# A change to a kernel

A Trainium2 kernel in Tile. Each change is traced through the code before it is run; then its result is given, and at the end why.

## The inputs

From the reference program:

~~~python
D_MODEL = 1024
BATCH = 1
SEQ = 512
DEPTH = 2
GRID_W = 64
CTX_LEN = 256
N_MOD = 9
ATTN_HEAD_DIM = 64
ATTN_WIDTH = D_MODEL // 2
ATTN_HEADS = ATTN_WIDTH // ATTN_HEAD_DIM
RWKV_HEAD_DIM = 64
RWKV_WIDTH = D_MODEL - ATTN_WIDTH
RWKV_HEADS = RWKV_WIDTH // RWKV_HEAD_DIM
NA_ROWS = 8
NA_COLS = 16
DECAY_LORA = 64
ICLR_LORA = 64
GATE_LORA = 128
D_FF = ((8 * D_MODEL // 3 + 127) // 128) * 128
RWKV_IN = 3 * RWKV_WIDTH + DECAY_LORA + ICLR_LORA + GATE_LORA
D_IN = 3 * ATTN_WIDTH + RWKV_IN
RWKV_SPLITS = (RWKV_WIDTH, 2 * RWKV_WIDTH, 3 * RWKV_WIDTH,
               3 * RWKV_WIDTH + DECAY_LORA, 3 * RWKV_WIDTH + DECAY_LORA + ICLR_LORA)
ATTN_SCALE = ATTN_HEAD_DIM ** -0.5
RMS_EPS = 1e-6
LNX_EPS = 64e-5
L2_EPS = 1e-24
NEG_INF = -1e30
kernel_name = 'hybrid_na_rwkv7_macaron_dit'
_drawn_inputs = setup_inputs
def setup_inputs(seed: int = 0) -> dict:
    key = jax.random.key(seed)
    ks = jax.random.split(key, 25)
    L, D, f32 = DEPTH, D_MODEL, jnp.float32
    def nrm(k, shape, scale):
        return scale * jax.random.normal(k, shape, f32)
    def uni(k, shape, lo, hi):
        return jax.random.uniform(k, shape, f32, lo, hi)
    return {
        'x': nrm(ks[0], (BATCH, SEQ, D), 1.0),
        'c': nrm(ks[1], (BATCH, D), 1.0),
        'ctx': nrm(ks[2], (BATCH, CTX_LEN, D), 1.0),
        'c_ctx': nrm(ks[3], (D,), 1.0),
        'w_mod': nrm(ks[4], (L, D, N_MOD * D), 0.5 * D ** -0.5),
        'b_mod': nrm(ks[5], (L, N_MOD * D), 0.02),
        'norm_gain': 1.0 + nrm(ks[6], (L, 3, D), 0.05),
        'ffn_up': nrm(ks[7], (L, 2, D, 2 * D_FF), D ** -0.5),
        'ffn_down': nrm(ks[8], (L, 2, D_FF, D), D_FF ** -0.5),
        'w_in': nrm(ks[9], (L, D, D_IN), D ** -0.5),
        'q_gain': 1.0 + nrm(ks[10], (L, ATTN_HEAD_DIM), 0.05),
        'k_gain': 1.0 + nrm(ks[11], (L, ATTN_HEAD_DIM), 0.05),
        'na_bias': nrm(ks[12], (L, ATTN_HEADS, 2 * NA_ROWS - 1, 2 * NA_COLS - 1), 0.1),
        'shift_mu': uni(ks[13], (L, RWKV_IN), 0.0, 1.0),
        'decay_w0': uni(ks[14], (L, 2, RWKV_WIDTH), -6.0, -1.0),
        'decay_w2': nrm(ks[15], (L, 2, DECAY_LORA, RWKV_WIDTH), 0.5 * DECAY_LORA ** -0.5),
        'iclr_a0': nrm(ks[16], (L, 2, RWKV_WIDTH), 0.1),
        'iclr_a2': nrm(ks[17], (L, 2, ICLR_LORA, RWKV_WIDTH), ICLR_LORA ** -0.5),
        'gate_g2': nrm(ks[18], (L, GATE_LORA, RWKV_WIDTH), GATE_LORA ** -0.5),
        'key_k': 0.85 + nrm(ks[19], (L, RWKV_WIDTH), 0.05),
        'key_a': 1.0 + nrm(ks[20], (L, RWKV_WIDTH), 0.05),
        'bonus_u': nrm(ks[21], (L, RWKV_HEADS, RWKV_HEAD_DIM), 0.1),
        'lnx_gain': 1.0 + nrm(ks[22], (L, RWKV_WIDTH), 0.05),
        'lnx_bias': nrm(ks[23], (L, RWKV_WIDTH), 0.02),
        'w_out': nrm(ks[24], (L, D, D), D ** -0.5),
    }
def setup_inputs(seed=0):
    import zlib
    import numpy as np
    out = dict(_drawn_inputs(seed))
    spreads = {}
    factors = {'q_gain': 8.0,
     'k_gain': 8.0,
     'na_bias': 8.0,
     'decay_w2': 7.621,
     'iclr_a0': 8.0,
     'key_k': 3.01,
     'key_a': 3.043,
     'lnx_gain': 6.746,
     'lnx_bias': 8.0}
    for name, (base, spread) in spreads.items():
        noise = np.random.default_rng([zlib.crc32(name.encode()), seed]).standard_normal(out[name].shape)
        drawn = base * np.exp(spread * noise) if base else spread * noise
        out[name] = jnp.asarray(drawn.astype(out[name].dtype))
    for name, factor in factors.items():
        out[name] = (out[name] * factor).astype(out[name].dtype)
    return out
~~~

## The kernel

This version passes the check below. Parts that the changes do not touch are left out, as marked.

~~~python
from contextlib import ExitStack
import numpy as np
import concourse.bass as bass
import concourse.tile as tile
from concourse import mybir
from concourse._compat import with_exitstack
F32 = mybir.dt.float32
F32R = mybir.dt.float32r
AF = mybir.ActivationFunctionType
ALU = mybir.AluOpType
AX = mybir.AxisListType
PSUM = bass.MemoryType.PSUM
DRAM = bass.MemoryType.DRAM
L, D, NL, NC, GW = 2, 1024, 512, 256, 64
T = NL + NC
KD = D // 128
NF = 22
FGROUPS = tuple((f, f + 2) for f in range(0, NF - 4, 2)) + ((NF - 4, NF),)
XW = T + 2
XH = T // 2 + 2
LAT, CTX = slice(0, NL), slice(NL, T)
XLAT, XCTX = slice(0, NL), slice(NL + 2, XW)
H, HD, NP = 8, 64, 4
NG = NP // 2
CH, NCK = 32, T // 32
DC = float(np.exp(-0.5))
C_ID, C_MEAN, C_B64, C_J, C_MG, C_RST, C_BO2, C_EPS = (
    0, 128, 130, 258, 386, 450, 706, 708)
NCONST = 712
V_MU, V_W0, V_A0, V_KK, V_KA, V_BU, V_LG, V_LB, V_QG, V_KG, V_NG, V_BM = (
    0, 14, 22, 30, 34, 38, 42, 46, 50, 51, 52, 76)
NVEC = 76 + 72
B_S, B_O, B_U, SW = slice(0, 64), slice(64, 96), slice(96, 128), 2048
SR, VR, UR = (slice(0, 64), slice(64, 128)), (slice(64, 96), slice(0, 32)), (slice(96, 128), slice(32, 64))
def rev(ap):
    a = [list(x) for x in ap.ap]
    s, n = a[-1]
    return bass.AP(tensor=ap.tensor, offset=ap.offset + s * (n - 1), ap=a[:-1] + [[-s, n]])
def free_ap(ap, dims, offset=0):
    return bass.AP(tensor=ap.tensor, offset=ap.offset + offset, ap=[list(ap.ap[0])] + [list(d) for d in dims])
TAGS = dict(x=(2 * XH, 6), r=(2 * XH, 10), g3=(772, 3), z=(2 * XH, 3), k=(4 * XH, 2), sp=(520, 8), ob=(512, 4), ro=(256, 5),
            st=(SW, 8), w2=(512, 4), wr=(512, 3), q4=(1024, 3))
PARTS = ("st",) * 3 + ("k",) * 2 + ("sp",) * 8 + ("ob",) * 4 + ("q4",) + ("z",) * 2 + ("x",) * 6 + ("r",) * 2
BANKS = dict(g=2, ch=1, co=1, p=2, a=2)
OUTS = (0, 2, 4, 6)
E = dict(g=(10.4, 1.0), q=(12.35, 1.0), a=(2.7, 3.2), b=(3.25, 10.0), s=(4.09, 30.0), ap=(0.45, 1.43), c=(0.1, 5.5), o=(0.18, 0.83), m=(0.1, 2.25))
def drive(tc, *streams):
    now, live, first = 0.0, [[0.0, g, rank] for rank, g in streams], tc.cur_priority
    prio = {rank: first + rank * 200000 for rank, _ in streams}
    while live:
        for s in live:
            if s[0] > now:
                continue
            tc.cur_priority = prio[s[2]]
            step = next(s[1], "end")
            prio[s[2]] = tc.cur_priority
            if step == "end":
                live.remove(s)
                break
            if step is not None:
                s[0] = max(now + step[0], now + step[1])
                now += step[0]
                break
        else:
            now = max(now + 0.2, min((s[0] for s in live if s[0] > now), default=0.0))
    tc.cur_priority = max(prio.values())
def interleave(gen, filler):
    for n, _ in enumerate(gen):
        for _ in range(5 if n < 2 else 1):
            next(filler, None)
    for _ in filler:
        pass
QUADS = [slice(32 * q, 32 * q + 32) for q in range(4)]
HALVES = [slice(0, 64), slice(64, 128)]
class Net:
    def __init__(self, ctx, tc, a):
        self.tc, self.nc, self.a = tc, tc.nc, a
        nc = self.nc
        g = lambda name, bufs, **kw: ctx.enter_context(tc.tile_pool(name=name, bufs=bufs, **kw))
        self.cp = g("cp", 1)
        self.wp = g("wp", 2)
        self.pp = g("pp", 1, space=PSUM)
        self.dp = g("dp", 1, space=DRAM)
        self.consts = self.cp.tile([128, NCONST], F32, name="consts")
        nc.sync.dma_start(out=self.consts, in_=a["consts"])
        self.vecs = []
        for l in range(L):
            v = self.cp.tile([128, NVEC], F32, name=f"vecs{l}")
            nc.sync.dma_start(out=v, in_=a["vecs"][l])
            self.vecs.append(v)
        self.cs = self.cp.tile([128, KD, 32], F32, name="cs")
        c_raw = self.t("x", "c_raw", 256).rearrange("p (k c) -> p k c", c=32)
        nc.sync.dma_start(out=c_raw, in_=a["cvec"])
        nc.scalar.activation(self.cs, c_raw, AF.Silu)
        self.mods = [self.cp.tile([128, 9, KD, 2], F32, name=f"mods{l}") for l in range(L)]
        self.gs = {}
        self.mus, self.qg = [], []
        for l in range(L):
            t = self.cp.tile([128, 1], F32, name=f"qg{l}")
            nc.vector.tensor_scalar(t, self.vec(l, V_QG), HD ** -0.5, None, ALU.mult)
            self.qg.append(t)
            t = self.cp.tile([128, 28], F32, name=f"mus{l}")
            mu = self.vecs[l][:, V_MU:V_MU + 14]
            nc.vector.tensor_scalar(t[:, 0:14], mu, -1.0, 1.0, ALU.mult, ALU.add)
            nc.vector.tensor_scalar(t[:, 14:28], mu, 0.5, None, ALU.mult)
            self.mus.append(t)
    def t(self, tag, name, n=None, dt=F32):
        size, bufs = TAGS[tag]
        return self.wp.tile([128, n or size], dt, name=name, tag=tag, bufs=bufs)
    def small(self, name, shape, bufs=4):
        return self.wp.tile(shape, F32, name=name, bufs=bufs)
    def bank(self, tag, name, shape=(128, 512)):
        return self.pp.tile(list(shape), F32, name=name, tag=tag, bufs=BANKS[tag])
    def c(self, start, n=128):
        return self.consts[:, start:start + n]
    def eps(self, i):
        return self.consts[:, C_EPS + i:C_EPS + i + 1]
    def vec(self, l, i):
        return self.vecs[l][:, i:i + 1]
    def tt(self, out, a, b, op, eng=None):
        (eng or self.nc.vector).tensor_tensor(out=out, in0=a, in1=b, op=op)
    def stt(self, out, a, s, b, op0, op1):
        self.nc.vector.scalar_tensor_tensor(out=out, in0=a, scalar=s, in1=b, op0=op0, op1=op1)
    def act(self, out, in_, f, **kw):
        self.nc.scalar.activation(out, in_, f, **kw)
    def mod(self, l, i, tag, cols, bank):
        nc = self.nc
        ps = self.bank(bank, "modps", (128, 256))
        step = max(D, cols)
        for c0 in range(0, KD * D, step):
            ws = []
            for c in range(c0, c0 + step, cols):
                w = self.t(tag, "wmod", cols)
                nc.sync.dma_start(out=w, in_=self.a["w_mod"][l, i, :, c:c + cols])
                ws += [(c + g, w[:, g:g + 256]) for g in range(0, cols, 256)]
            yield E["m"]
            for c, w in ws:
                kt, q = c // D, c % D // 8
                nc.tensor.matmul(ps[q:q + 32], lhsT=self.cs[:, kt], rhs=w, start=kt == 0, stop=kt == KD - 1)
        sb = self.t("ro", "modsb", 256)
        nc.vector.tensor_copy(sb, ps)
        pt = self.bank(bank, "modpt", (128, 256))
        for h in range(2):
            nc.tensor.transpose(pt[:, 128 * h:128 * h + 128], sb[:, 128 * h:128 * h + 128], self.c(C_ID))
        src = pt.rearrange("p (h g q) -> p g h q", h=2, g=4)[:, :, :, 0:2]
        bm = self.vecs[l][:, V_BM + 8 * i:V_BM + 8 * i + 8]
        dst = self.mods[l][:, i]
        self.tt(dst.rearrange("p (g h) s -> p g h s", h=2), src, free_ap(bm, [[2, 4], [1, 2], [0, 2]]), ALU.add)
        s = i // 3
        if i % 3 == 1:
            gt = self.cp.tile([128, KD, 2], F32, name=f"gs{l}_{s}")
            ng = self.vecs[l][:, V_NG + 8 * s:V_NG + 8 * s + 8]
            self.stt(gt, dst, 1.0, free_ap(ng, [[1, KD], [0, 2]]), ALU.add, ALU.mult)
            self.gs[l, s] = gt
        if i in (2, 8):
            nc.vector.tensor_scalar(dst, dst, 0.5, None, ALU.mult)
    def split(self, src, hi, lo, scale=None):
        if scale is None:
            self.act(hi, src, AF.Copy)
            self.tt(lo, src, hi.bitcast(F32), ALU.subtract)
        else:
            self.act(hi, src, AF.Copy, scale=scale)
            self.stt(lo, src, scale, hi.bitcast(F32), ALU.mult, ALU.subtract)
    def prep_begin(self, l, s, ctx):
        if s != 1:
            self.raw = self.up_weights(l, s // 2, 0)
            self.parts = self.operand_parts()
        self.xh, self.xl, self.bs = {}, {}, [[] for _ in range(7)]
        self.prep_key, self.prep_ctx = (l, s), ctx
    def squares(self, kt):
        x, w = self.x[kt], T if self.prep_ctx else NL
        if kt == 0:
            self.acc = self.t("z", "acc", T)
            self.act(self.acc[:, 0:w], x[:, 0:w], AF.Square)
        else:
            sq = self.t("g3", "sq", T)
            self.act(sq[:, 0:w], x[:, 0:w], AF.Square)
            self.tt(self.acc[:, 0:w], self.acc[:, 0:w], sq[:, 0:w], ALU.add)
    def prep(self, kt):
        if kt < 4:
            xh, xl = [self.t("r" if kt == 3 else "x", f"x{n}{kt}", XW, F32R) for n in "hl"]
        else:
            t = self.t("st", f"x2{kt}", 2 * XW, F32R)
            xh, xl = t[:, 0:XW], t[:, XW:2 * XW]
        self.xh[kt], self.xl[kt] = xh, xl
        l, s = self.prep_key
        gs, x = self.gs[l, s], self.x[kt]
        for xs, hs, j in ((LAT, XLAT, 0), (CTX, XCTX, 1)):
            self.split(x[:, xs], xh[:, hs], xl[:, hs], gs[:, kt, j:j + 1])
        self.split(self.mods[l][:, 3 * s, kt], xh[:, NL:NL + 2], xl[:, NL:NL + 2])
        self.squares(kt)
    def operand_parts(self):
        for tag in PARTS:
            t = self.t(tag, "b", dt=F32R)
            for o in range(0, TAGS[tag][0] - XH + 1, XH):
                yield t[:, o:o + XH]
    @staticmethod
    def half(ctx):
        return XH if ctx else NL // 2 + 2
    def prep_wino(self, kt, tag="g3"):
        l, s = self.prep_key
        h = self.half(self.prep_ctx)
        x0, x1 = [self.t(tag, f"xs{i}", 2 * XH) for i in range(2)]
        for k, t in ((kt, x0), (kt + 4, x1)):
            for xs, j in ((LAT, 0), (CTX, 1))[:2 if self.prep_ctx else 1]:
                self.act(t[:, xs], self.x[k][:, xs], AF.Copy, scale=self.gs[l, s][:, k, j:j + 1])
            self.act(t[:, 2 * h - 4:2 * h].rearrange("p (a c) -> p a c", a=2), free_ap(self.mods[l][:, 3 * s, k], [[0, 2], [1, 2]]), AF.Copy)
        a, b = slice(0, h), slice(h, 2 * h)
        def part(i, src):
            hi, lo = next(self.parts)[:, 0:h], next(self.parts)[:, 0:h]
            self.split(src, hi, lo)
            self.bs[i].append((hi, lo))
        part(0, x0[:, a])
        part(1, x1[:, a])
        self.tt(x0[:, a], x0[:, b], x0[:, a], ALU.subtract, self.nc.gpsimd)
        self.tt(x0[:, b], x1[:, b], x0[:, b], ALU.subtract, self.nc.gpsimd)
        part(5, x1[:, b])
        self.tt(x1[:, b], x1[:, b], x0[:, a], ALU.subtract, self.nc.gpsimd)
        part(2, x1[:, b])
        part(3, x0[:, b])
        part(4, x0[:, a])
        self.tt(x1[:, a], x1[:, b], x1[:, a], ALU.subtract)
        part(6, x1[:, a])
        self.squares(kt)
        self.squares(kt + 4)
    def prep_end(self):
        nc = self.nc
        w = T if self.prep_ctx else NL
        nt = w // 128
        ps = self.bank("a", "ssps", (128, nt, 2))
        for t in range(nt):
            nc.tensor.matmul(ps[:, t, :], lhsT=self.acc[:, 128 * t:128 * t + 128], rhs=self.c(C_MEAN, 2),
                             start=True, stop=True)
        sd = self.small("sd", [128, nt], 2)
        self.act(sd, ps[:, :, 0], AF.Sqrt, bias=self.eps(0))
        rs = self.small("rs", [128, nt], 2)
        nc.vector.reciprocal(rs, sd)
        self.rstd = self.t("z", "rstd", XW)
        xctx, n = (XCTX, NL) if self.prep_key[1] == 1 else (CTX, w)
        for t0, hs in ((0, XLAT), (4, xctx))[:2 if self.prep_ctx else 1]:
            pb = self.bank("a", "rsps")
            for t in range((hs.stop - hs.start) // 128):
                nc.tensor.matmul(pb[:, 128 * t:128 * t + 128], lhsT=rs[:, t0 + t:t0 + t + 1].to_broadcast([128, 128]),
                                 rhs=self.c(C_ID), start=True, stop=True)
            self.act(self.rstd[:, hs], pb[:, 0:hs.stop - hs.start], AF.Copy)
        nc.vector.memset(self.rstd[:, n:n + 2], 1.0)
    def weight(self, src):
        lo, raw, hi = self.t("w2", "wlo", dt=F32R), self.t("wr", "wraw"), self.t("w2", "whi", dt=F32R)
        self.nc.sync.dma_start(out=raw.rearrange("p (a b c) -> p a b c", a=src.shape[1], c=128) if len(src.shape) == 4 else
                               raw.rearrange("p (k c) -> p k c", k=4), in_=src)
        self.split(raw, hi, lo)
        return [(hi[:, c:c + 128], lo[:, c:c + 128]) for c in range(0, 512, 128)]
    def product(self, w, xh, xl, segs, banks="g"):
        nc = self.nc
        nk = len(w)
        for i, (c0, c1) in enumerate(segs):
            ps = self.bank(banks[i % len(banks)], "mm")[:, 0:c1 - c0]
            for k, (hi, lo) in enumerate(w):
                for n, (wt, xt) in enumerate(((hi, xh), (hi, xl), (lo, xh))):
                    nc.tensor.matmul(ps, lhsT=wt, rhs=xt[k][:, c0:c1], start=k == 0 and n == 0, stop=k == nk - 1 and n == 2)
            yield c0, c1, ps
    def project(self, src, ctx, name):
        segs = ((0, 512), (512, XW)) if ctx else ((0, 256), (256, NL + 2))
        t = self.t("g3", name, XW)
        for c0, c1, ps in self.product(self.weight(src[:, 0:4]) + self.weight(src[:, 4:8]), self.xh, self.xl, segs):
            self.tt(t[:, c0:c1], ps, self.rstd[:, c0:c1], ALU.mult)
        return t
    def streams(self, ctx):
        return ((XLAT, LAT, NL), (XCTX, CTX, NL + 1))[:2 if ctx else 1]
    def up_weights(self, l, j, f):
        raw = self.t("st", "raw").rearrange("p (g n) -> p g n", g=4)
        self.nc.sync.dma_start(out=raw.rearrange("p g n -> p (g n)"), in_=self.a["ffn_up"][l, j, f])
        return raw
    def up(self, raw, ctx, hh, hl):
        nc = self.nc
        h = self.half(ctx)
        a, b = slice(0, h), slice(h, 2 * h)
        t1, t2 = self.t("g3", "up_g", 2 * XH), self.t("g3", "up_u", 2 * XH)
        a11, a12, a21, a22 = [raw[:, i] for i in range(4)]
        s1, s2 = self.t("wr", "s1"), self.t("wr", "s2")
        sub, pool = ALU.subtract, nc.gpsimd
        n = [0]
        def product(i, w):
# ... lines 284 to 291 left out
            for k in range(4):
                c = slice(128 * k, 128 * k + 128)
                for m, (wt, xt) in enumerate(((hi, 0), (hi, 1), (lo, 0))):
                    nc.tensor.matmul(ps, lhsT=wt[:, c], rhs=self.bs[i][k][xt], start=k == 0 and m == 0, stop=k == 3 and m == 2)
            return ps
        w, e = 2 * h - 4, 2 * h - 2
        parts = ((LAT, w), (CTX, w + 1))[:2 if ctx else 1]
        def gated(hs):
            for xs, c in parts:
                xs = slice(max(xs.start, hs.start), min(xs.stop, hs.stop))
                if xs.start < xs.stop:
                    self.stt(t2[:, xs], t2[:, xs], t2[:, c:c + 1], t1[:, xs], ALU.add, ALU.mult)
            self.split(t2[:, hs], hh[:, hs], hl[:, hs])
# ... lines 305 to 317 left out
        p = product(4, s1)
        self.tt(t1[:, b], t1[:, b], p, ALU.add)
        self.tt(t2[:, b], t2[:, a], p, ALU.add)
        self.tt(t2[:, h:e], t2[:, h:e], self.rstd[:, h:e], ALU.mult)
        p = product(5, a12)
        self.tt(t1[:, b], t1[:, b], p, ALU.add)
        self.tt(t1[:, h:e], t1[:, h:e], self.rstd[:, h:e], ALU.mult)
        for xs, c in parts:
            self.act(t1[:, xs], t1[:, xs], AF.Silu, bias=t1[:, c:c + 1])
        gated(slice(h, w))
        p = product(6, a22)
        self.tt(t2[:, a], t2[:, a], p, sub)
        self.tt(t2[:, a], t2[:, a], self.rstd[:, a], ALU.mult)
        gated(a)
    def ffn(self, l, j, ctx, after):
        s = 2 * j
        self.prep_end()
        raw = self.raw
        for f0, f1 in FGROUPS:
            hh, hl = [], []
            for f in range(f0, f1):
                now = raw
                if f + 1 < NF:
                    raw = self.up_weights(l, j, f + 1)
                h2 = self.t("st", "h2", 2 * T, F32R)
                hh.append(h2[:, 0:T])
                hl.append(h2[:, T:2 * T])
                self.up(now, ctx, hh[-1], hl[-1])
                yield
            last = f1 == NF
            yield from self.accumulate(self.a["ffn_down"][l, j], f0, f1 - f0, hh, hl, ctx, self.mods[l][:, 3 * s + 2], after if last else lambda m: None, "gp")
    def accumulate(self, src, k0, n, hh, hl, ctx, gate, after, banks="g"):
        nc = self.nc
        segs = ((0, 512), (512, T)) if ctx else ((0, 256), (256, 512))
        for m in range(4):
            if n == 2:
                w = self.weight(src[m, :, :, k0:k0 + 2])
# ... lines 355 to 360 left out
            yield
    def residual(self, product, m, gate):
        for c0, c1, ps in product:
            j = c0 // NL
            xs = self.x[m][:, c0:c1]
            self.stt(xs, ps, gate[:, m, j:j + 1], xs, ALU.mult, ALU.add)
    def head_rms(self, sq, nt, mean, tag, bank):
        nc = self.nc
        ps = self.bank(bank, "hss", (128, nt, 2))
        for t in range(nt):
            nc.tensor.matmul(ps[:, t, :], lhsT=sq[:, 128 * t:128 * t + 128], rhs=self.c(C_BO2, 2), start=True, stop=True)
        sd = self.small("hsd" + bank, [128, nt, 2])
        if mean:
            self.act(sd, ps, AF.Sqrt, scale=1.0 / HD, bias=self.eps(0))
        else:
            nc.vector.tensor_scalar(sd, ps, 1e-24, None, ALU.max)
            self.act(sd, sd, AF.Sqrt)
        nc.vector.reciprocal(sd, sd)
        rs = self.t(tag, "hrs", 128 * nt)
        nc.vector.tensor_scalar(rs.rearrange("p (t c) -> p t c", c=64), free_ap(sd, [[1, 2 * nt], [0, 64]]), 1.0, None, ALU.mult)
        out = []
        for t0 in range(0, nt, 4):
            pb = self.bank(bank, "hrb")
            for t in range(t0, min(t0 + 4, nt)):
                nc.tensor.matmul(pb[:, 128 * (t - t0):128 * (t - t0) + 128], lhsT=rs[:, 128 * t:128 * t + 128], rhs=self.c(C_ID), start=True, stop=True)
            out.append(pb)
        return out
    def qkv(self, l, p, last):
        nc = self.nc
        for u in range(3):
            ctx = not (last and u == 0)
            t = self.project(self.a["w_in"][l, 4 * u + p], ctx, "pin")
            q = self.t("g3", "qkv"[u], T)
            moves = [(q[:, LAT], t[:, XLAT], NL)] + ([(q[:, CTX], t[:, XCTX], NL + 1)] if ctx else [])
            if u == 0:
                moves[0] = (q[:, LAT].rearrange("p (b i c) -> p i b c", b=4, c=16),
                            t[:, XLAT].rearrange("p (i b c) -> p i b c", b=4, c=16), NL)
            elif u == 2:
                tv = t[:, XLAT].rearrange("p (r c) -> p r c", c=GW)
                moves[0:1] = [(q[:, 0:384].rearrange("p (g r c) -> p r g c", g=3, r=8),
                               tv[:, :, 8:56].rearrange("p r (g c) -> p r g c", g=3), NL),
                              (q[:, 384:448].rearrange("p (r c) -> p r c", r=8), tv[:, :, 0:8], NL),
                              (q[:, 448:512].rearrange("p (r c) -> p r c", r=8), tv[:, :, 56:64], NL)]
            for dst, src, b in moves:
                self.act(dst, src, AF.Identity, bias=t[:, b:b + 1])
            if u < 2:
                w = T if ctx else NL
                sq = self.t("g3", "sqh", T)
                self.act(sq[:, 0:w], q[:, 0:w], AF.Square)
                g = self.qg[l] if u == 0 else self.vec(l, V_KG)
                for pb, ds in zip(self.head_rms(sq, w // 128, True, "g3", "a"), (LAT, CTX)):
                    self.stt(q[:, ds], q[:, ds], g, pb[:, 0:ds.stop - ds.start], ALU.mult, ALU.mult)
            if u == 2:
                t = self.t("g3", "vt", T)
                self.transposed_tiles(t, q)
                q = t
            nc.sync.dma_start(out=self.qkd[p, u][:, 0:T if ctx else NL], in_=q[:, 0:T if ctx else NL])
            yield E["q"]
    def transposed_tiles(self, out, src):
        for t0, t1 in ((0, 512), (512, T)):
            pt = self.bank("a", "vtps")
            for t in range(t0, t1, 128):
                self.nc.tensor.transpose(pt[:, t - t0:t - t0 + 128], src[:, t:t + 128], self.c(C_ID))
            self.act(out[:, t0:t1], pt[:, 0:t1 - t0], AF.Copy)
    KEYS = (((8, 16, 1, 0), (0, 8, 2, 24)), ((8, 16, 2, 16),), ((24, 16, 2, 16),), ((40, 16, 1, 0), (56, 8, 2, -24)))
    KG = (((0, 0), (3, 0)), ((0, 0), (1, 0)), ((1, 0), (2, 0)), ((2, 0), (3, 64)))
    def attention(self, l, p, last):
        nc = self.nc
        qk = []
        for u in range(3):
            w = NL if last and u == 0 else T
            t = self.t("x", "qkv"[u] + "t", T)
            nc.sync.dma_start(out=t[:, 0:w], in_=self.qkd[p, u][:, 0:w])
# ... lines 434 to 439 left out
        def slots(b):
            full = slice(0, 128)
            if b > 3:
                return [(4, full, 0), (5, full, 128)]
            (g0, _), (g1, k1) = self.KG[b]
            return [(4, full, 256), (5, full, 384), (g0, full, 0), (g1, slice(k1, k1 + 64) if g1 == 3 else full, 128)]
        def scores(b, e):
# ... lines 447 to 455 left out
            y = (0, 1, 1, 2)[b]
            if y not in nab:
                t = self.t("x", "nab", T).rearrange("p (e c) -> p e c", e=3)
                nc.sync.dma_start(out=t[:, 0:2], in_=self.a["nab"][l, p, y])
# ... lines 460 to 464 left out
            for c0, n, g, step in self.KEYS[b]:
                nc.tensor.matmul(ps[:, o:o + 8 * n * g], lhsT=lq,
                                 rhs=free_ap(k[rows, c0:c0 + 1], [[step, g], [GW, 8], [1, n]]), start=True, stop=True)
                o += 8 * n * g
            nc.tensor.matmul(ps[:, 256:512], lhsT=lq, rhs=k[rows, CTX], start=True, stop=True)
            sb = self.t("w2", "sc", 512)
            nc.vector.tensor_tensor_reduce(out=sb.rearrange("p (a c) -> p a c", a=2),
                                           in0=ps.rearrange("p (a c) -> p a c", a=2),
                                           in1=free_ap(nab[y][:, e], [[256 * (2 - e), 2], [1, 256]]), scale=-1.0,
                                           scalar=3.0e38, op0=ALU.add, op1=ALU.min, accum_out=nm)
            self.softmax(sb, sb, -1.0, nm)
            return sb
        def transposed(b, sb):
            sl = slots(b)
            pt = self.bank("a", "pt", (128, 128 * len(sl)))
            for s, (_, ks, j) in enumerate(sl):
                n = ks.stop - ks.start
                if ks.start:
                    nc.tensor.matmul(pt[ks, 128 * s:128 * s + 128], lhsT=sb[:, j:j + n], rhs=self.c(C_ID), start=True, stop=True)
                else:
                    nc.tensor.transpose(pt[ks, 128 * s:128 * s + 128], sb[:, j:j + n], self.c(C_ID))
            pb = self.t("wr", "pb", 128 * len(sl))
            if ks != slice(0, 128):
                self.act(pb[:, 0:384], pt[:, 0:384], AF.Copy)
                self.act(pb[ks, 384:512], pt[ks, 384:512], AF.Copy)
            else:
                self.act(pb, pt, AF.Copy)
            return pb
        lag = 2
        for n in range(len(units) + lag):
# ... lines 495 to 511 left out
        nc.sync.dma_start(out=self.yd[p][:, 0:NL if last else T], in_=out[:, 0:NL if last else T])
        self.done[p] = True
    def softmax(self, out, in_, sign, nm):
        nc = self.nc
        sm = self.small("sm", [128, 1])
        self.act(out, in_, AF.Exp, scale=sign, bias=nm, accum_out=sm)
        rc = self.small("rc", [128, 1])
        nc.vector.reciprocal(rc, sm)
        nc.vector.tensor_scalar(out, out, rc, None, ALU.mult)
    def shifted(self, l, m, ctx):
        nc = self.nc
        t = self.project(self.a["w_in"][l, 12 + m], ctx, "pin")
        pad = self.t("g3", "pad", T + 4)
        lo = 0 if ctx else NC + 1
        nc.gpsimd.memset(free_ap(pad[:, lo:lo + 1], [[NC + 1 if ctx else NL + 1, 2]]), 0.0)
        nc.gpsimd.memset(pad[:, T + 2:T + 3], 0.0)
        if ctx:
            self.act(pad[:, 1:1 + NC], t[:, XCTX], AF.Identity, bias=t[:, NL + 1:NL + 2])
        self.act(pad[:, NC + 2:NC + 2 + NL], t[:, XLAT], AF.Identity, bias=t[:, NL:NL + 1])
        out = self.t("g3", "sh", T)
        mu = self.mus[l][:, m:m + 1], self.mus[l][:, 14 + m:15 + m]
        for o0, o1, b in ((0, NC, 0), (NC, T, NC + 1))[0 if ctx else 1:]:
# ... lines 534 to 540 left out
    def low_rank_inputs(self, l, last):
# ... lines 542 to 547 left out
        yield E["g"]
        t = self.shifted(l, 13, not last)
        o = NC if last else 0
        sg = self.t("z", "sg", T)
# ... lines 552 to 555 left out
    def rkv(self, l, p, last):
        nc = self.nc
        blocks = lambda t: t.rearrange("p (b t) -> p b t", t=256)
        for u in range(3):
            ctx = not (last and u == 0)
            t = self.shifted(l, 4 * u + p, ctx)
            if u < 2:
                b = 0 if ctx else 1
                nc.sync.dma_start(out=self.rkvd[p, b:3, :, u].rearrange("b p t -> p b t"), in_=blocks(t[:, 256 * b:T]))
            else:
                nc.sync.dma_start(out=self.vt[p], in_=t[:, 0:T])
                self.values_by_tokens(p, t)
            if u == 1:
                kk = self.t("g3", "kk", T)
                self.act(kk, t[:, 0:T], AF.Square, scale=self.vec(l, V_KK + p))
                for i, pb in enumerate(self.head_rms(kk, 6, False, "g3", "a")):
                    n = (512, 256)[i]
                    sl = slice(512 * i, 512 * i + n)
                    self.stt(kk[:, sl], t[:, sl], self.rv[:, 28 + p:29 + p], pb[:, 0:n], ALU.mult, ALU.mult)
                nc.sync.dma_start(out=self.rkvd[p, :, :, 2].rearrange("b p t -> p b t"), in_=blocks(kk))
            yield E["g"]
    def rwkv_setup(self, l):
        nc = self.nc
        x0, x1 = [self.t("k", f"k{i}") for i in range(2)]
        nc.gpsimd.memset(x0[:, 0:1536], 0.0)
        nc.gpsimd.memset(x1[:, 0:1536], 0.0)
        self.xs = [t[:, o:o + 512].rearrange("p (e n v) -> p e n v", e=2, n=4) for t, o in ((x0, 0), (x1, 0), (x0, 512), (x0, 1024))]
        self.tinv = x1[:, 512:1536]
        nc.gpsimd.memset(free_ap(self.tinv, [[33, 32]]), 1.0)
        v = self.cp.tile([128, 32], F32, name="rv")
        vv = self.vecs[l]
        nc.vector.tensor_scalar(v[:, 0:8], vv[:, V_W0:V_W0 + 8], 0.5, None, ALU.mult)
        nc.vector.tensor_scalar(v[:, 8:16], vv[:, V_A0:V_A0 + 8], -0.5, None, ALU.mult)
        nc.vector.tensor_scalar(v[:, 16:20], vv[:, V_KA:V_KA + 4], -1.0, 2.0, ALU.mult, ALU.add)
        nc.gpsimd.tensor_scalar(v[:, 20:24], vv[:, V_KA:V_KA + 4], -0.5, None, ALU.mult)
        nc.gpsimd.tensor_scalar(v[:, 24:28], vv[:, V_KA:V_KA + 4], -1.0, None, ALU.mult)
        nc.gpsimd.tensor_scalar(v[:, 28:32], vv[:, V_KK:V_KK + 4], -1.0, None, ALU.mult)
        self.rv = v
    @staticmethod
    def span(b, d):
        n = (0, 512, 256)[b] if d else 256 * b
        return slice(n, n + 256)
# ... lines 598 to 659 left out
    @staticmethod
    def block(st, e, d, c):
        o = 1024 * e + 512 * d + 128 * c
        return st[:, o:o + 128]
    @staticmethod
    def blocks(st, e, d):
        o = 1024 * e + 512 * d
        return st[:, o:o + 512].rearrange("p (c m) -> p c m", c=4)
    def rwkv_block(self, l, p, b, emit, ltd, g):
# ... lines 669 to 673 left out
        lora = self.wp.tile([128, 2, 128], F32, name="lora", bufs=2)
# ... lines 675 to 750 left out
    def free_stage(self, p, u):
        n = 12 * (p // 2) + 4 * (u // 2) + 2 * (p % 2) + u % 2
        if n >= 4 and not self.qkv_done[NP - 1]:
            return False
        n -= TAGS["st"][1]
        return n < 0 or self.chained[n // 12] > 2 * (n % 12 // 4) + n % 2
    def rwkv_solve(self, g, b):
# ... lines 758 to 774 left out
        py = self.bank("p", "py", (128, 32, 16))
# ... lines 776 to 783 left out
        for u, _, rows in units:
# ... lines 785 to 787 left out
        for y in range(2):
            for u in (2 * b, 2 * b + 1):
                nc.gpsimd.memset(free_ap(g["stage"][y, u][UR[1]], [[128, 8], [1, 32]], 1024 + 96), 0.0)
        return tt
    def rwkv_chain(self, l, i, last):
        nc = self.nc
        yield from self.until(lambda: self.groups[i] is not None and self.groups[i]["applied"])
        g = self.groups[i]
        for e, rows in enumerate(SR):
# ... lines 797 to 799 left out
        for u in range(6):
            emit = not (last and u < 2)
            yield from self.until(lambda: g["applied"] > u)
            bl = lambda y, e, d, c: self.block(g["stage"][y, u], e, d, c)
            heads = [(y, d, 2 * y + d) for y in range(2) for d in range(2)]
            if emit:
# ... lines 806 to 834 left out
        for y in range(2):
            self.done[NP + 2 * i + y] = True
    def rwkv_values(self, i, j):
        for e in range(2):
            self.nc.sync.dma_start(out=self.xs[j % 4][VR[e], e], in_=self.vd[i, j, e])
    def values_by_tokens(self, p, v):
        nc = self.nc
        vf, vb = [self.t("r", f"v{d}", T).rearrange("p (k c) -> p k c", k=6) for d in range(2)]
        for k0, k1 in ((0, 4), (4, 6)):
            ps = self.bank("p", "vt", (128, k1 - k0, 128))
            for k in range(k0, k1):
                nc.tensor.transpose(ps[:, k - k0], v[:, 128 * k:128 * k + 128], self.c(C_ID))
            self.act(vf[:, k0:k1], ps, AF.Copy)
        for i0, i1 in ((0, 4), (4, 6)):
# ... lines 849 to 858 left out
    def rwkv_read(self, l, i, u, of, ob):
        nc = self.nc
        sl = slice(128 * u, 128 * u + 128)
        bv = self.t("ro", "bv").rearrange("p (y t) -> p y t", y=2)
        for y in range(2):
            nc.sync.dma_start(out=bv[:, y], in_=self.bvd[2 * i + y][:, sl])
        pj = self.bank("a", "pj", (128, 2, 2, 64))
        both = lambda t, d: t.rearrange("p e (y d) v -> p e y d v", d=2)[:, :, :, d]
        nc.tensor.matmul(pj, lhsT=self.c(C_J), rhs=both(ob, 1), start=True, stop=True)
        o = self.t("ro", "o").rearrange("p (y e v) -> p y e v", y=2, e=2)
        self.tt(o.rearrange("p y e v -> p e y v"), both(of, 0), pj, ALU.add)
        o4 = o.rearrange("p y e v -> p (y e) v")
        st = self.small("rst", [128, 2, 4])
        nc.vector.tensor_reduce(out=st[:, 0], in_=o4, axis=AX.X, op=ALU.add)
        nc.gpsimd.tensor_scalar(st[:, 0], st[:, 0], 1.0 / 64, None, ALU.mult)
        self.tt(o4, o4, free_ap(st[:, 0], [[1, 4], [0, 64]]), ALU.subtract, self.nc.gpsimd)
        sq = self.t("ro", "osq").rearrange("p (n v) -> p n v", n=4)
        self.act(sq, o4, AF.Square)
        nc.vector.tensor_reduce(out=st[:, 1], in_=sq, axis=AX.X, op=ALU.add)
        self.act(st[:, 1], st[:, 1], AF.Sqrt, scale=1.0 / 64, bias=self.eps(2))
        nc.vector.reciprocal(st[:, 1], st[:, 1])
        self.tt(o4, o4, free_ap(st[:, 1], [[1, 4], [0, 64]]), ALU.mult, self.nc.gpsimd)
        pt = self.bank("a", "pt2", (128, 2, 128))
        yt = self.t("ro", "ry").rearrange("p (y t) -> p y t", y=2)
        for y in range(2):
            nc.tensor.transpose(pt[:, y], o[:, y].rearrange("p e v -> p (e v)"), self.c(C_ID))
            self.act(yt[:, y], pt[:, y], AF.Identity, scale=self.vec(l, V_LG + 2 * i + y), bias=self.vec(l, V_LB + 2 * i + y))
        self.tt(yt, yt, bv, ALU.add, nc.gpsimd)
        gg = self.t("ro", "gg")
        nc.sync.dma_start(out=gg, in_=self.a["gg2"][l][:, 256 * i:256 * i + 256])
        pg = self.bank("a", "pg", (128, 2, 128))
# ... lines 890 to 893 left out
        for y in range(2):
            nc.sync.dma_start(out=self.yd[NP + 2 * i + y][:, n:n + 128], in_=yt[:, y])
    def mix_out(self, l, ctx, k0, n, tag, after):
        w = T if ctx else NL
        hh, hl = [], []
        for k in range(k0, k0 + n):
            t = self.t("z", "yl", T)
            self.nc.sync.dma_start(out=t[:, 0:w], in_=self.yd[k][:, 0:w])
            h2 = [self.t(tag, "o2", T, F32R) for _ in range(2)] if tag == "x" else self.t(tag, "o2", 2 * T, F32R).rearrange("p (a t) -> a p t", a=2)
            hh.append(h2[0])
            hl.append(h2[1])
            self.split(t[:, 0:w], hh[-1][:, 0:w], hl[-1][:, 0:w])
        for _ in self.accumulate(self.a["w_out"][l], k0, n, hh, hl, ctx, self.mods[l][:, 5], after):
            yield E["o"]
    def spill(self, kt):
        self.nc.sync.dma_start(out=self.xd[kt], in_=self.x[kt])
    def reload(self):
        self.x = [self.t("r", f"x{k}", T) for k in range(KD)]
        for k in range(KD):
            self.nc.sync.dma_start(out=self.x[k], in_=self.xd[k])
    def until(self, ready):
        while not ready():
            yield None
    def projections(self, l, last):
        yield from self.low_rank_inputs(l, last)
        for p in range(NP):
            yield from self.rkv(l, p, last)
            self.rkv_done[p] = True
            if p:
                yield from self.qkv(l, p - 1, last)
                self.qkv_done[p - 1] = True
        yield from self.qkv(l, NP - 1, last)
        self.qkv_done[NP - 1] = True
    def attentions(self, l, last):
        for p in range(NP):
            yield from self.until(lambda: self.qkv_done[NP - 1])
            yield from self.attention(l, p, last)
    def all_blocks(self, l, last):
        for i in range(NG):
            yield from self.rwkv_blocks(l, i, last)
    def solves(self, l):
        for i in range(NG):
            yield from self.rwkv_solves(l, i)
    def chains(self, l, last):
        for i in range(NG):
            yield from self.rwkv_chain(l, i, last)
    def outs(self, l, last, after):
        nop = lambda m: None
        yield from self.until(lambda: self.qkv_done[NP - 1])
        for i, k in enumerate(OUTS):
            yield from self.until(lambda: all(self.done[k:k + 2]))
            if i == 0:
                yield from self.until(lambda: self.groups[NG - 1] is not None and "bonus" in self.groups[NG - 1])
                self.reload()
            yield from self.mix_out(l, not last, k, 2, "st" if i == 3 else "x", after if i == 3 else nop)
    def fillers(self, l, ids, tag, cols, bank, ready=lambda: True):
        yield from self.until(ready)
        for i in ids:
            yield from self.mod(l, i, tag, cols, bank)
    def mix(self, l, last, after):
        self.rkvd = self.dp.tile([NP, 3, 128, 3, 256], F32, name=f"rkv{l}")
        self.vt = self.dp.tile([NP, 128, T], F32, name=f"vt{l}")
        self.qkd = self.dp.tile([NP, 3, 128, T], F32, name=f"qk{l}")
        self.vd = self.dp.tile([NG, 24, 2, 32, 4, 64], F32, name=f"v{l}")
        self.yd = self.dp.tile([2 * NP, 128, T], F32, name=f"y{l}")
        self.bvd = self.dp.tile([NP, 128, T], F32, name=f"bv{l}")
        self.groups, self.done = [None] * NG, [False] * (2 * NP)
        self.rkv_done, self.qkv_done, self.chained = [False] * NP, [False] * NP, [0] * NG
        self.prep_end()
        self.rwkv_setup(l)
        mods = [] if last else [(3, self.fillers(l + 1, (1, 0, 2, 4, 3, 5, 7, 6, 8), "g3", 512, "a", lambda: self.qkv_done[NP - 1]))]
        drive(self.tc, (0, self.chains(l, last)), (1, self.solves(l)), (2, self.all_blocks(l, last)), (3, self.projections(l, last)), *mods,
              (3, self.attentions(l, last)), (3, self.outs(l, last, after)))
    def run(self, out):
        nc = self.nc
        self.x = [self.t("r", f"x{k}", T) for k in range(KD)]
        for _ in self.mod(0, 1, "st", SW, "a"):
            pass
        for k in range(4):
            for m in (k, k + 4):
                nc.sync.dma_start(out=self.x[m], in_=self.a["x"][:, m])
        for _ in self.mod(0, 0, "st", SW, "g"):
            pass
        self.prep_begin(0, 0, True)
        for k in range(4):
            self.prep_wino(k, "x" if k < 3 else "g3")
        mods = self.fillers(0, (2, 4, 3, 5, 7, 6, 8), "ro", 256, "a")
        for l in range(L):
            last = l == L - 1
            self.xd = self.dp.tile([KD, 128, T], F32, name=f"xd{l}")
            def to_mix(m):
                if m == 0:
                    self.prep_begin(l, 1, True)
                for k in (m, m + 4):
                    self.prep(k)
                    self.spill(k)
            def to_ffn(m):
                if m == 0:
                    self.prep_begin(l, 2, not last)
                self.prep_wino(m)
            def onward(m):
                if last:
                    for k in (m, m + 4):
                        nc.sync.dma_start(out=out[:, k], in_=self.x[k][:, LAT])
                    return
                if m == 0:
                    self.prep_begin(l + 1, 0, True)
                self.prep_wino(m)
            interleave(self.ffn(l, 0, True, to_mix), mods)
            self.mix(l, last, to_ffn)
            interleave(self.ffn(l, 1, not last, onward), iter(()))
@with_exitstack
def kernel_body(ctx, tc, *aps):
    a = dict(zip(_INS, aps))
    n = Net(ctx, tc, a)
    n.run(aps[-1])
_INS = ["x", "cvec", "consts", "vecs", "w_mod", "ffn_up", "ffn_down", "w_in", "w_out", "lora", "gg2", "nab"]
def _consts():
    c = np.zeros((128, NCONST), np.float32)
    r = np.arange(128)
    c[:, C_ID:C_ID + 128] = np.eye(128)
    c[:, C_MEAN:C_MEAN + 2] = 1.0 / D
    c[:, C_B64:C_B64 + 128] = (r[:, None] // 64) == (r[None, :] // 64)
# ... lines 1017 to 1027 left out
def _pack(i):
# ... lines 1029 to 1037 left out
    v = np.zeros((L, 128, NVEC), np.float32)
    tl = lambda y: y.reshape(L, -1, 128).transpose(0, 2, 1)
    for k, s in (("shift_mu", V_MU), ("decay_w0", V_W0), ("iclr_a0", V_A0), ("key_k", V_KK), ("key_a", V_KA),
                 ("bonus_u", V_BU), ("lnx_gain", V_LG), ("lnx_bias", V_LB), ("norm_gain", V_NG), ("b_mod", V_BM)):
# ... lines 1042 to 1047 left out
    o["w_mod"] = f(i["w_mod"].reshape(L, KD, 128, 9, 1024).transpose(0, 3, 2, 1, 4).reshape(L, 9, 128, KD * D))
    o["ffn_up"] = f(i["ffn_up"].reshape(L, 2, KD, 128, 2, NF, 128).transpose(0, 1, 5, 3, 4, 2, 6).reshape(L, 2, NF, 128, 2048))
    o["ffn_down"] = f(i["ffn_down"].reshape(L, 2, NF, 128, 2, 4, 128).transpose(0, 1, 5, 3, 4, 2, 6))
    o["w_in"] = f(i["w_in"].reshape(L, KD, 128, 26, 128).transpose(0, 3, 2, 1, 4))
    o["w_out"] = f(i["w_out"].reshape(L, KD, 128, 2, 4, 128).transpose(0, 4, 2, 3, 1, 5))
    o["lora"] = f(np.concatenate([i["decay_w2"].transpose(0, 2, 1, 3), i["iclr_a2"].transpose(0, 2, 1, 3)], 1))
    o["gg2"] = f(i["gate_g2"])
    cols = np.arange(GW)
    start = np.clip(cols - 8, 0, GW - 16)
    nb = np.zeros((L, H, 3, 128, 256), np.float32)
    pi, pc = np.arange(128) // 16, np.arange(128) % 16
    for y, b in enumerate((0, 1, 3)):
# ... lines 1060 to 1069 left out
        nb[:, :, y] = np.where(ok, i["na_bias"][:, :, dr, dc], np.float32(-1e30))
    o["nab"] = f(nb.reshape(L, NP, 2, 3, 128, 256).transpose(0, 1, 3, 4, 2, 5))
    return o
_OUTS = [((128, KD, NL), "float32")]
def kernel(**inputs):
    import concourse.bacc as _bacc
    from concourse.bass_utils import run_bass_kernel_spmd as _run
    packed = _pack({k: np.asarray(v) for k, v in inputs.items()})
    nc = _bacc.Bacc("TRN2", target_bir_lowering=False, num_devices=1)
    arrays, args = {}, []
    for name in _INS:
        y = np.ascontiguousarray(packed[name])
        arrays[f"in_{name}_dram"] = y
        args.append(nc.dram_tensor(f"in_{name}_dram", y.shape, mybir.dt.from_np(y.dtype), kind="ExternalInput").ap())
    for i, (shape, dtype) in enumerate(_OUTS):
        args.append(nc.dram_tensor(f"out_{i}_dram", shape, mybir.dt.from_np(np.dtype(dtype)), kind="ExternalOutput").ap())
# ... lines 1086 to 1091 left out
~~~

## The check

Each version is built for the chip and then run in the instruction-level simulator with its race detector on. The run must end, and the outputs must be finite and agree with the reference within bounds. A version can fail by a data race, a semaphore race, a deadlock, NaN or inf, wrong values, a read of memory that it has not written, or a refusal by the build. The simulator fills memory that was never written with NaN and refuses most reads of bytes that still belong to an earlier tile. Tile gives a tile its slot at its first write; tiles of one tag take their slots in the order in which the code first writes them, while other ready work may be reordered; a deadlock over slots is found when the kernel is built. The race detector takes semaphore waits and drains, with what follows from them, as order. Queue order serves between TensorE's matmuls and transposes, except in the row-tile case below; on another engine it does not order a compute instruction's write after an earlier compute instruction's read, whatever the distance. It also counts as data races, when nothing orders them, two engines on one PSUM bank and 32-partition quadrant, reads included; two matmuls from different row tiles of one tiling mode into one bank and quadrant; and two Pool instructions in which different Q7 cores both read or both write the same 16 partitions, the cores being counted from each operand's start partition. A wait on an engine's compute instruction covers its earlier compute instructions. Most reads of SBUF or PSUM bytes last written under another tensor's name are refused, padding included.

## Change 1, to the kernel above

~~~diff
--- before.py
+++ after.py
@@ -240,8 +240,7 @@
         for t0, hs in ((0, XLAT), (4, xctx))[:2 if self.prep_ctx else 1]:
             pb = self.bank("a", "rsps")
             for t in range((hs.stop - hs.start) // 128):
-                nc.tensor.matmul(pb[:, 128 * t:128 * t + 128], lhsT=rs[:, t0 + t:t0 + t + 1].to_broadcast([128, 128]),
-                                 rhs=self.c(C_ID), start=True, stop=True)
+                nc.tensor.transpose(pb[:, 128 * t:128 * t + 128], rs[:, t0 + t:t0 + t + 1].to_broadcast([128, 128]), self.c(C_ID))
             self.act(self.rstd[:, hs], pb[:, 0:hs.stop - hs.start], AF.Copy)
         nc.vector.memset(self.rstd[:, n:n + 2], 1.0)
     def weight(self, src):
@@ -376,13 +375,11 @@
             nc.vector.tensor_scalar(sd, ps, 1e-24, None, ALU.max)
             self.act(sd, sd, AF.Sqrt)
         nc.vector.reciprocal(sd, sd)
-        rs = self.t(tag, "hrs", 128 * nt)
-        nc.vector.tensor_scalar(rs.rearrange("p (t c) -> p t c", c=64), free_ap(sd, [[1, 2 * nt], [0, 64]]), 1.0, None, ALU.mult)
         out = []
         for t0 in range(0, nt, 4):
             pb = self.bank(bank, "hrb")
             for t in range(t0, min(t0 + 4, nt)):
-                nc.tensor.matmul(pb[:, 128 * (t - t0):128 * (t - t0) + 128], lhsT=rs[:, 128 * t:128 * t + 128], rhs=self.c(C_ID), start=True, stop=True)
+                nc.tensor.transpose(pb[:, 128 * (t - t0):128 * (t - t0) + 128], free_ap(sd, [[1, 2], [0, 64]], 2 * t), self.c(C_ID))
             out.append(pb)
         return out
     def qkv(self, l, p, last):
~~~

### Trace

1. The diff, in order.
 - Hunk 1, `prep_end`: each fp32 `matmul` into `pb` (bank tag "a", name "rsps") becomes `nc.tensor.transpose`. The input is `rs[:, t0+t]` broadcast to [128,128], and the identity is `self.c(C_ID)`.
 - Hunk 2a, `head_rms`: tile `rs` (name "hrs", tag given by the caller, "g3" in the printed calls) and its VectorE `tensor_scalar` fill are removed.
 - Hunk 2b, `head_rms`: the matmul into `pb` ("hrb") becomes a transpose of `free_ap(sd, [[1, 2], [0, 64]], 2 * t)`, read straight from `sd` [128, nt, 2].

2. Values of hunk 1. The old result was `lhsT.T @ I`, so out[m, j] = rs[j, t0+t] for every m. The transpose gives out[m, j] = in[j, m] = rs[j, t0+t]. With context, t0=0 covers t=0..3 and t0=4 covers t=0..1, so the columns are 0..5 of `rs` [128, 6]. For `prep_key[1] == 1`, `XCTX` spans 514..770, which is 256 columns and 2 trips. Nothing changes in value.

3. Values of hunk 2b. The old column was `rs[:, 128*t + c]`, filled from flat element (128t+c)//64 = 2t + c//64 of `sd`. The new pattern starts at 2t and takes 2 steps of 1, each repeated 64 times, so column c reads 2t + c//64. Trip t=0 reads elements 0 and 1, t=3 reads 6 and 7, and t=5 reads 10 and 11, the last pair of `sd` when nt=6. For nt=4 the last trip is t=3, elements 6 and 7 of 8. Every read stays inside the tile.

4. Who writes those bytes? `sd` is filled whole by `self.act(sd, ps, AF.Sqrt, ...)`, or by `tensor_scalar(sd, ps, 1e-24, ...)` and then Sqrt, and `nc.vector.reciprocal(sd, sd)` follows. `free_ap` keeps `ap.tensor` and the partition entry, so the name and dependency tracking are those of `sd`. The removed fill carried the VectorE-to-TensorE dependency; could TensorE now run early? No: the transpose reads `sd` itself, and Tile derives a semaphore wait on the reciprocal.

5. PSUM. The transposes write 128 columns each at 0, 128, 256 and 384, so `pb` fills one 2 KiB bank. A transpose may clear the written bits of the whole bank, but nothing accumulates there; the Trainium skill's PSUM page says four 128x128 transposes packed in one bank are fine for that reason. Outputs are fp32 and start at partition 0, so the 2-byte pairing behaviour does not arise. All are full-array tiles on one engine, so no row-tile conflict arises. Readers `self.act(self.rstd...)` and `self.stt(q...)` wait on the writes as before.

6. Unwritten reads. With nt=4 in `qkv`, only `pb[:, 0:512]` of the first bank is read. With nt=6, the second `pb` holds columns 0..255 and its reader takes 256. In `prep_end`, the act reads exactly the transposed width. Closed.

7. Slots. "g3" has 3 buffers. In `qkv` the first-write order was pin, q, sqh, hrs; hrs had to take pin's slot after pin's last read. Without it the next projection takes that slot instead, a weaker demand. In `rkv` the order pin, pad, sh, kk, hrs loses only its last member. `sd` ("hsda", 4 buffers) lives until the transposes, which wait only on its reciprocal and on a bank of "a". The order hss, hrb, hrb over 2 banks is unchanged: the second hrb needs hss read by the first op on `sd`, which comes before the reciprocal. No new cycle forms. Any `head_rms` calls in left-out lines would lose a tile too, whatever tag they pass.

8. Is the operand legal? Hunk 1's broadcast AP already served as `lhsT` with step 0. Hunk 2b's input has dims [2, 64] beyond the partition, while printed transposes take 2-D inputs, one flattened explicitly by `rearrange("p e v -> p (e v)")`. The partition step stays in dim 0, the element count is 128, and the SBUF page's 4-D start and step/num form can encode a zero step. Printed matmuls take several free dims only on the moving side, as in `rhs=both(ob, 1)`. The Trainium skill does not say that the weight side must be flat. Whether the builder's `transpose` compares shapes dimension by dimension is not visible, so no fault can be shown, but this is the open risk.

9. Precision. A transpose moves fp32 values, where the old product multiplied by 1 and added zeros. The result is the same or more exact, and `sd` is finite, since eps or the 1e-24 floor guards the reciprocal.

10. Forecast: addresses, values, waits and slots all hold. The riskiest new access is the 3-D `free_ap(sd, [[1, 2], [0, 64]], 2 * t)` as transpose input. The line closing its contents is `nc.vector.reciprocal(sd, sd)`, while its form rests on the general operand encoding. A pass is expected, with a build refusal as the alternative.

Verdict before the run: it passes the check (chance of passing: 71 in 100).

### Result

The version was refused by the build.

~~~text
AssertionError: matmul: the stationary operand (lhsT) lowers to [[12, 128], [1, 2], [0, 64]], which must be a [K, M] pattern with exactly one free dimension (got 3 dims including the partition dim); slice or rearrange lhsT so its free dims merge (the compiler back end: "RHS AP can only have one free dimension")
  line 55, in drive: step = next(s[1], "end")
  line 917, in projections: yield from self.rkv(l, p, last)
  line 568, in rkv: for i, pb in enumerate(self.head_rms(kk, 6, False, "g3", "a")):
  line 382, in head_rms: nc.tensor.transpose(pb[:, 128 * (t - t0):128 * (t - t0) + 128], free_ap(sd, [[1, 2], [0, 64]], 2 * t), self.c(C_ID))
~~~

## Trying a fix

The message concerns the transpose that hunk 2b put in `head_rms`, met from `rkv` with nt=6. A row of `sd` holds 6*2 = 12 elements, hence [12, 128]; the new `free_ap(sd, [[1, 2], [0, 64]], 2 * t)` supplies [1, 2] and [0, 64]. These steps cannot merge, and the stationary operand may have only one free dimension here. The removed `hrs` tile had laid the repeats out flat. A repair can feed each head's 64 equal columns separately, one [0, 64] pattern each, from elements 2t and 2t+1, into partitions 0..63 and 64..127. That keeps `hrs` away, unlike restoring its fill. `transposed` already uses a transpose for the lower half and an identity matmul at partition 64. The broadcast in `prep_end` has one free dimension and was already built.

~~~diff
--- before.py
+++ after.py
@@ -380,5 +380,7 @@
             pb = self.bank(bank, "hrb")
             for t in range(t0, min(t0 + 4, nt)):
-                nc.tensor.transpose(pb[:, 128 * (t - t0):128 * (t - t0) + 128], free_ap(sd, [[1, 2], [0, 64]], 2 * t), self.c(C_ID))
+                cols = slice(128 * (t - t0), 128 * (t - t0) + 128)
+                nc.tensor.transpose(pb[0:64, cols], free_ap(sd, [[0, 64]], 2 * t), self.c(C_ID))
+                nc.tensor.matmul(pb[64:128, cols], lhsT=free_ap(sd, [[0, 64]], 2 * t + 1), rhs=self.c(C_ID), start=True, stop=True)
             out.append(pb)
         return out
~~~

Both stationary operands now have one free dimension of 64 elements. The two outputs fill all 128 partitions of each 128-column piece, from the same elements as before. Each contracts over all 128 rows, so no row tiles differ, and their quadrants are disjoint with nothing accumulated. No tile is added. Instructions per t rise from one to two. The remaining risk is a second fault hidden in a left-out caller or in the untested run of `prep_end`; a pass is likely. Chance of passing: 88 in 100.

The patched version passed the check.

The run confirms the one-dimension operands and the rest of the change for the check, `prep_end` included, though no run tested either hunk alone; the patched version was not run on a chip. The patch cures the fault and keeps the `hrs` tile and its fill out. It gives up part of the change: partitions 64 to 127 of each piece come from an identity matmul, not a transpose.

## Why change 1 failed

Outside `perf_mode=DoubleRow`, the builder takes a stationary operand only when its free dimensions merge into one, and the input of `nc.tensor.transpose` is that operand. The two free dimensions here could merge only if the outer step equalled the inner step times the inner count; for two values repeated 64 times that would be 0 × 64 = 0, but the outer step here is 1. The rule comes from the message. Before the change the VectorE fill protected these lines: it read the stepped pattern and wrote flat columns for `lhsT=rs[:, 128 * t:128 * t + 128]`.

On a chip. The build refuses this version, so no program exists and nothing reaches a chip.

The trace in hindsight. Step 8 went wrong. It reached the right operand, noted that "Printed matmuls take several free dims only on the moving side", and then let "the SBUF page's 4-D start and step/num form" stand for the stationary operand. That form describes operands in general and does not show what the weight side accepts. The step also looked for a dimension-by-dimension shape comparison in `transpose`, which is not the test that refused.

The printed code pointed to the limit. The removed `tensor_scalar` multiplied by 1.0 only to expand a stepped pattern into flat columns, and `o[:, y].rearrange("p e v -> p (e v)")` flattens a transpose input by hand. With `out = in.T @ identity`, the input stands where `lhsT` stands, so the question was whether its two free dimensions merge. Step 10 ranked this operand as the riskiest yet rested its form on the same general encoding. The values of steps 2 and 3 and the slot argument of step 7 hold.

To carry over. When a change drops a staging copy and feeds a stepped or broadcast pattern straight into a matmul's `lhsT` (outside `perf_mode=DoubleRow`) or a TensorE transpose's input, check that its free dimensions merge into one: at the least, the outer step must equal the inner step times the inner count.
